# A change to a kernel

A Trainium2 kernel in Tile for eight cores. Each change is traced through the code before it is run; then its result is given, and at the end why.

## The inputs

From the reference program:

~~~python
D_MODEL = 2048
BATCH = 1
SEQ = 256
DEPTH = 1
CONV_CH = D_MODEL // 2
CONV_K = 31
HEAD_DIM = 128
HEADS_PER_GROUP = 4
DILATED_GROUPS = ((128, 1), (512, 4), (2048, 16))
N_GROUPS = len(DILATED_GROUPS)
N_ATTN_HEADS = HEADS_PER_GROUP * N_GROUPS
ATTN_WIDTH = N_ATTN_HEADS * HEAD_DIM
ATTN_OUT_WIDTH = HEADS_PER_GROUP * HEAD_DIM
BAND_BLOCK = 128
OFF_Q = 2 * CONV_CH
OFF_K = OFF_Q + ATTN_WIDTH
OFF_V = OFF_K + ATTN_WIDTH
OFF_G = OFF_V + ATTN_WIDTH
IN_COLS = OFF_G + 2 * D_MODEL
PEER_HEADS = 8
PEER_NKEYS = 128
PEER_EXPERTS = PEER_NKEYS * PEER_NKEYS
PEER_TOPK = 16
PEER_QDIM = 256
PEER_HALF = PEER_QDIM // 2
PEER_CHUNK = 128
EPS = 1e-6
kernel_name = "hybrid_conv_dilatedattn_peer_adaln"
_drawn_inputs = setup_float32
def setup_float32(seed: int = 0) -> dict:
    key = jax.random.key(0)
    ks = jax.random.split(key, 24)
    D, L = D_MODEL, DEPTH
    nrm = lambda k, shape, s: jax.random.normal(k, shape, jnp.float32) * s
    return {
        "x": nrm(ks[0], (BATCH, SEQ, D), 1.0),
        "c": nrm(ks[1], (BATCH, D), 1.0),
        "norm1_g": 1.0 + nrm(ks[2], (L, D), 0.02),
        "norm2_g": 1.0 + nrm(ks[3], (L, D), 0.02),
        "w_ada": nrm(ks[4], (L, D, 6 * D), 0.5 * D ** -0.5),
        "b_ada": nrm(ks[5], (L, 6 * D), 0.01),
        "w_in": nrm(ks[6], (L, D, IN_COLS), D ** -0.5),
        "conv_dw": nrm(ks[7], (L, CONV_K, CONV_CH), CONV_K ** -0.5),
        "conv_db": nrm(ks[8], (L, CONV_CH), 0.01),
        "conv_ln_g": 1.0 + nrm(ks[9], (L, CONV_CH), 0.02),
        "conv_ln_b": nrm(ks[10], (L, CONV_CH), 0.01),
        "w_conv_out": nrm(ks[11], (L, CONV_CH, D), CONV_CH ** -0.5),
        "b_conv_out": nrm(ks[12], (L, D), 0.01),
        "q_norm_g": 1.0 + nrm(ks[13], (L, N_ATTN_HEADS, HEAD_DIM), 0.02),
        "k_norm_g": 1.0 + nrm(ks[14], (L, N_ATTN_HEADS, HEAD_DIM), 0.02),
        "w_attn_o": nrm(ks[15], (L, ATTN_OUT_WIDTH, D), ATTN_OUT_WIDTH ** -0.5),
        "w_out": nrm(ks[16], (L, D, D), D ** -0.5),
        "peer_w_q": nrm(ks[17], (L, D, PEER_HEADS * PEER_QDIM), D ** -0.5),
        "peer_sub_keys": nrm(ks[18], (L, PEER_HEADS, 2, PEER_NKEYS, PEER_HALF), PEER_HALF ** -0.5),
        "peer_w_up": nrm(ks[19], (L, PEER_EXPERTS, D), D ** -0.5),
        "peer_w_down": nrm(ks[20], (L, PEER_EXPERTS, D), PEER_HEADS ** -0.5),
    }
def setup_float32(seed=0):
    import zlib
    import numpy as np
    out = dict(_drawn_inputs(seed))
    spreads = {}
    factors = {'norm1_g': 8.0,
     'norm2_g': 22.509,
     'b_ada': 6.273,
     'conv_db': 35.296,
     'conv_ln_g': 25.219,
     'conv_ln_b': 52.955,
     'b_conv_out': 37.258,
     'q_norm_g': 8.0,
     'k_norm_g': 8.0}
    for name, (base, spread) in spreads.items():
        noise = np.random.default_rng([zlib.crc32(name.encode()), seed]).standard_normal(out[name].shape)
        drawn = base * np.exp(spread * noise) if base else spread * noise
        out[name] = __import__('jax').numpy.asarray(drawn.astype(out[name].dtype))
    for name, factor in factors.items():
        out[name] = (out[name] * factor).astype(out[name].dtype)
    return out
def setup_inputs():
    return {k: jnp.asarray(v).astype(jnp.bfloat16) for k, v in setup_float32(0).items()}
~~~

## The kernel

This version passes the check below. Parts that the changes do not touch are left out, as marked.

~~~python
import contextlib
import concourse.bass as bass
from concourse import mybir
from concourse.masks import make_identity
G8 = [list(range(8))]
E8 = ("core_a", "core_b", "hbm")
F32 = mybir.dt.float32
F16 = mybir.dt.float16
BF = mybir.dt.bfloat16
I32 = mybir.dt.int32
U32 = mybir.dt.uint32
A = mybir.ActivationFunctionType
O = mybir.AluOpType
AX = mybir.AxisListType
EPS = 1e-6
DEPTH = 4
OFF_Q, OFF_K, OFF_V, OFF_G = 2048, 3584, 5120, 6656
def input_shard_spec():
    return {
        "norm2_g": (None, E8),
        "conv_dw": (None, None, E8),
        "conv_db": (None, E8),
# ... lines 23 to 32 left out
    }
def exchange(tc, items):
    with tc.collective(replica_groups=G8, shared_outs=[it[0] for it in items], sems=len(items)) as cc:
        incs = []
        for sem, (o, i, kind, pat) in zip(cc.sems, items):
            incs.append(cc.remote_dma_broadcast_einops(o, i, remote_sem=sem, **{kind: pat}))
        return [cc.wait_inc(sem, inc, acquire=[it[0]]) for sem, inc, it in zip(cc.sems, incs, items)]
def kernel(tc, ins, outs):
    nc = tc.nc
    ET = mybir.EngineType
    with tc.manual_schedule(engines={ET.PE, ET.DVE, ET.Activation, ET.SP}):
        _body(tc, ins, outs)
def _body(tc, ins, outs):
    nc = tc.nc
    V, S, P, T = nc.vector, nc.scalar, nc.gpsimd, nc.tensor
    flight, holds = [], []
    def behind(i, other, why):
        tc.add_manual_dep(i.ins, other.ins.name, mybir.DependencyInfo(mybir.DependencyClass.Sync, mybir.DependencyReason.DATA), reason=why)
    depth = [DEPTH]
    def load(out, in_):
        i = nc.sync.dma_start(out=out, in_=in_)
        if len(flight) >= depth[0]:
            behind(i, flight[-depth[0]], "load depth")
        while holds:
            behind(i, holds.pop(), "exchange first")
        flight.append(i)
    def rsqrt(o, x_, tmp, n):
        V.tensor_single_scalar(tmp[:, 0:n].bitcast(I32), x_.bitcast(I32), 1, op=O.arith_shift_right)
        V.tensor_scalar(o.bitcast(I32), tmp[:, 0:n].bitcast(I32), -1.0, 1597463007.0, op0=O.mult, op1=O.add)
        for _ in range(2):
            V.tensor_tensor(tmp[:, 0:n], o, o, op=O.mult)
            V.scalar_tensor_tensor(tmp[:, 0:n], tmp[:, 0:n], -0.5, x_, op0=O.mult, op1=O.mult)
            V.scalar_tensor_tensor(o, tmp[:, 0:n], 1.5, o, op0=O.add, op1=O.mult)
    out = outs[0]
    with contextlib.ExitStack() as es:
        cst = es.enter_context(tc.sbuf_pool(name="cst", bufs=1))
        big = es.enter_context(tc.sbuf_pool(name="big", bufs=1))
        upp = es.enter_context(tc.sbuf_pool(name="upp", bufs=1))
        act = es.enter_context(tc.sbuf_pool(name="act", bufs=1))
        sm = es.enter_context(tc.sbuf_pool(name="sm", bufs=1))
        ps = es.enter_context(tc.psum_pool(name="ps", bufs=1))
        K = 1024
        def pa(name, bufs=4):
            return ps.tile([128, 512], F32, name=name, tag="a", bufs=bufs)
        def ptr(name, dt=F16):
            return ps.tile([128, 1024], dt, name=name, tag="t", bufs=2)
        def pss(name, shape=(128, 512), dt=F32):
            return ps.tile(list(shape), dt, name=name, tag="s", bufs=2)
        cT = cst.tile([128, 16], BF, name="cT")
        nc.sync.dma_start(out=cT[:], in_=ins["c"][0].rearrange("(p j) -> p j", p=128))
        vecB = cst.tile([34, 128], BF, name="vecB")
# ... lines 84 to 88 left out
        x = act.tile([128, 2, 2048], BF, name="x", offset=0)
        wada = ins["w_ada"][0].rearrange("(p j) n -> p j n", p=128)
        ada = [upp.tile([128, 16, 256], BF, name=f"ada{c}", offset=c * 8 * K) for c in range(5)]
        def load_ada(c):
            for h in range(4):
                load(ada[c][:, h * 4:h * 4 + 4], wada[:, h * 4:h * 4 + 4, bass.ds(pid * 256 + c * 2048, 256)])
        for a_ in range(2):
# ... lines 96 to 99 left out
        vecA = cst.tile([16, 128], BF, name="vecA")
        sdma(out=vecA[:], in_=ins["norm1_g"][0].rearrange("(j p) -> j p", p=128))
        bad = cst.tile([6, 256], BF, name="bad")
# ... lines 103 to 108 left out
        win = ins["w_in"][0].rearrange("(k p) n -> p k n", p=128)
        def load_w(dst, col, w=256, step=4):
            for h in range(0, 16, step):
                load(dst[:, h:h + step], win[:, h:h + step, bass.ds(col, w)])
        wg = big.tile([128, 2, 16, 128], BF, name="wg", offset=0)
        wqk = big.tile([128, 16, 512], BF, name="wqk", offset=8 * K)
        wv = big.tile([128, 16, 256], BF, name="wv", offset=24 * K)
        wgt = big.tile([128, 2, 16, 256], BF, name="wgt", offset=32 * K)
# ... lines 117 to 121 left out
        vecC = cst.tile([8, 128], BF, name="vecC")
# ... lines 123 to 126 left out
        skey = sm.tile([128, 2, 128], BF, name="skey")
# ... lines 128 to 131 left out
        wao = big.tile([128, 4, 256], BF, name="wao", offset=60 * K)
        load(wao[:], ins["w_attn_o"][0].rearrange("(r p) n -> p r n", p=128))
        wco = big.tile([128, 8, 256], BF, name="wco", offset=56 * K)
        for h in range(2):
            load(wco[:, h * 4:h * 4 + 4], ins["w_conv_out"][0].rearrange("(r p) n -> p r n", p=128)[:, h * 4:h * 4 + 4])
        xo = sm.tile([128, 2, 256], BF, name="xo")
# ... lines 138 to 141 left out
        id32 = cst.tile([128, 128], F32, name="id32")
        make_identity(nc, id32[:])
        iota = cst.tile([128, 128], F16, name="iota")
        P.iota(iota[:], pattern=[[1, 128]], base=0, channel_multiplier=0, allow_small_or_imprecise_dtypes=True)
        dist = act.tile([128, 512], I32, name="dist", offset=24 * K)
        P.iota(dist[:].rearrange("p (a b) -> p a b", a=2), pattern=[[128, 2], [-1, 256]], base=0, channel_multiplier=1)
        id16 = cst.tile([128, 128], F16, name="id16")
        V.tensor_copy(id16[:], id32[:])
        idb = cst.tile([128, 128], BF, name="idb")
        V.tensor_copy(idb[:], id32[:])
        ones = cst.tile([128, 128], F32, name="ones")
        V.memset(ones[:], 1.0)
        wrm = cst.tile([128, 512], BF, name="wrm")
        V.memset(wrm[:], 0.5)
        def warm(n):
            pw = pa("pw")
            for _ in range(n):
                T.matmul(pw[:], idb[:], wrm[:], start=True, stop=True)
        u = sm.tile([128, 286], F16, name="u")
        V.memset(u[:, 0:30], 0.0)
        th = sm.tile([128, 16], F32, name="th")
        S.activation(th[:], cT[:], A.Tanh, scale=0.5)
        sc_ = sm.tile([128, 16], F32, name="sc_")
        V.scalar_tensor_tensor(sc_[:], th[:], 1.0, cT[:], op0=O.add, op1=O.mult)
        sil = cst.tile([128, 16, 2], F16, name="sil")
        V.tensor_scalar(sil[:, :, 0], sc_[:], 0.5, None, op0=O.mult)
        V.scalar_tensor_tensor(sil[:, :, 1], sc_[:], 0.5, sil[:, :, 0], op0=O.mult, op1=O.subtract)
        xss = sm.tile([128, 2, 2], F32, name="xss")
        xn = act.tile([128, 2, 2048], F16, name="xn", offset=8 * K)
        xsc = act.tile([128, 2, 1024], F32, name="xsc", offset=16 * K)
        for a_ in range(2):
# ... lines 173 to 175 left out
        xr = sm.tile([128, 2], F32, name="xr")
        xs1 = sm.tile([128, 2], F32, name="xs1")
        rtmp = sm.tile([128, 8], F32, name="rtmp")
# ... lines 179 to 181 left out
        for a_ in range(2):
# ... lines 183 to 185 left out
        for ct in range(2):
            T.transpose(vpa[:, 64 + 6 * ct:70 + 6 * ct], bad[:, ct * 128:(ct + 1) * 128], idb[0:6, 0:6])
        vTA = cst.tile([128, 28], F32, name="vTA")
# ... lines 189 to 192 left out
        mod = cst.tile([128, 6, 2], F32, name="mod")
        def gemv(chs, name):
            n = len(chs)
            gp = pss(name)
            for i, c in enumerate(chs):
                for j in range(16):
                    for ct in range(2):
                        T.matmul(gp[:, (i * 2 + ct) * 2:(i * 2 + ct) * 2 + 2], ada[c][:, j, ct * 128:(ct + 1) * 128],
                                 sil[:, j, :], start=(i == 0 and j == 0 and ct == 0), stop=(j == 15), skip_group_check=True)
            gv = gp[:, 0:4 * n].rearrange("p (c t) -> p c t", t=2)
            c0 = chs[0]
            mv = mod[:, c0:c0 + n, :].rearrange("p a b -> p (a b)")
            V.tensor_copy(mv, gv[:, :, 0])
            V.tensor_tensor(mv, mv, gv[:, :, 1], op=O.add)
            V.tensor_tensor(mod[:, c0:c0 + n, :], mod[:, c0:c0 + n, :], bada[:, c0:c0 + n, :], op=O.add)
# ... lines 208 to 210 left out
        vT = cst.tile([128, 42], F32, name="vT")
        V.tensor_copy(vT[:, 0:34], vps[:, 0:34])
        lnh = cst.tile([128, 2], F32, name="lnh")
        V.tensor_scalar(lnh[:], vT[:, 32:34], 0.5, None, op0=O.mult)
        dg = upp.tile([128, 31, 128], BF, name="dg", offset=48 * K)
        def taps(k0, k1):
            for k in range(k0, k1):
                V.tensor_scalar(dg[:, k, :], idb[:], vT[:, k:k + 1], 0.5, op0=O.mult, op1=O.mult)
        taps(0, 12)
        xT = []
        for q in range(4):
            pt = ps.tile([128, 4, 256], F16, name=f"xT{q}", tag="a", bufs=4)
# ... lines 223 to 226 left out
        m1r = sm.tile([128, 8, 4], F32, name="m1r")
        exchange(tc, [(m1r[:], mod[:, 0:2, :].rearrange("p a b -> p (a b)"), "repeat", "R p f -> S p R f")])
        a1 = sm.tile([128, 16], F32, name="a1")
# ... lines 230 to 232 left out
        hT = act.tile([128, 16, 256], F16, name="hT", offset=16 * K)
# ... lines 234 to 240 left out
        qss = sm.tile([128, 2, 4], F32, name="qss")
        qn = upp.tile([128, 2, 512], F16, name="qn", offset=56 * K)
        vv = sm.tile([128, 2, 256], F16, name="vv")
        sq_ = sm.tile([128, 2, 128], F32, name="sq_")
        qr = sm.tile([128, 2, 4], F32, name="qr")
        pqk = [pa("pqk0"), None]
        def qk(a_, n0, n1):
            for n in range(n0, n1):
                k = korder[n]
                T.matmul(pqk[a_][:], hT[:, k, a_ * 128:(a_ + 1) * 128], wqk[:, k, :], start=(n == 0), stop=(n == 15))
        def qksq(a_):
            for i in range(4):
                S.activation(sq_[:, i % 2, :], pqk[a_][:, i * 128:(i + 1) * 128], A.Square, accum_out=qss[:, a_, i:i + 1])
# ... lines 254 to 259 left out
        msk = act.tile([128, 3, 512], F32, name="msk", offset=26 * K)
        dtmp = act.tile([128, 512], I32, name="dtmp", offset=32 * K)
# ... lines 262 to 267 left out
        bias = upp.tile([128, 2, 256], F32, name="bias", offset=62 * K)
# ... lines 269 to 283 left out
        tg = sm.tile([128, 256], F32, name="tg")
# ... lines 285 to 288 left out
        qkg = cst.tile([128, 2], F32, name="qkg")
        V.scalar_tensor_tensor(qkg[:], vT[:, 38:40], 128.0 ** -0.5, vT[:, 40:42], op0=O.mult, op1=O.mult)
        qkT = act.tile([128, 4, 256], F16, name="qkT", offset=32 * K)
        ptq = [ptr("ptq0"), ptr("ptq1")]
        for a_ in range(2):
# ... lines 294 to 299 left out
        md = sm.tile([128, 8], F32, name="md")
        mdv = md[:].rearrange("p (a j t) -> p a j t", a=2, j=2)
        nm = sm.tile([128, 4], F32, name="nm")
        sb_ = act.tile([128, 4, 256], F32, name="sb_", offset=28 * K)
        pr = upp.tile([128, 4, 256], F16, name="pr", offset=58 * K)
        prT = upp.tile([128, 4, 256], F16, name="prT", offset=60 * K)
        def score(ix):
            a_, j = ix // 2, ix % 2
            p_ = pss(f"psc{ix}")
            T.matmul(p_[:, 0:256], qkT[:, j, a_ * 128:(a_ + 1) * 128], qkT[:, 2 + j, :], start=True, stop=True)
            V.tensor_tensor(sb_[:, ix, :], p_[:, 0:256], bias[:, a_, :], op=O.add)
            V.reduce_max(mdv[:, a_, j, 0:1], sb_[:, ix, :], axis=AX.X)
            V.tensor_scalar(nm[:, ix:ix + 1], mdv[:, a_, j, 0:1], -1.0, None, op0=O.mult)
            S.activation(pr[:, ix, :], sb_[:, ix, :], A.Exp, bias=nm[:, ix:ix + 1], accum_out=mdv[:, a_, j, 1:2])
        def probT(ix):
            a_ = ix // 2
            pt = ptr(f"ptp{ix}")
            for kk in range(a_ + 1):
                T.transpose(pt[:, kk * 128:(kk + 1) * 128], pr[:, ix, kk * 128:(kk + 1) * 128], id16[:])
            S.copy(prT[:, ix, 0:(a_ + 1) * 128], pt[:, 0:(a_ + 1) * 128])
        def attnv(ix):
            a_, j = ix // 2, ix % 2
            for kk in range(a_ + 1):
                T.matmul(po[:, ix * 128:(ix + 1) * 128], prT[:, ix, kk * 128:(kk + 1) * 128], vv[:, kk, j * 128:(j + 1) * 128],
                         start=(kk == 0), stop=(kk == a_))
        tgt = act.tile([128, 4, 256], F32, name="tgt", offset=24 * K)
        pgt = [pa("pgt0"), None]
        def gate(i, ct):
            for k in range(16):
                T.matmul(pgt[i][:, ct * 256:(ct + 1) * 256], wgt[:, i, k, ct * 128:(ct + 1) * 128], hT[:, k, :],
                         start=(k == 0), stop=(k == 15))
        pc = pa("pc")
        def conv(k0, k1):
            for k in range(k0, k1):
                T.matmul(pc[:, 0:256], dg[:, k, :], u[:, k:k + 256], start=(k == 0), stop=(k == 30))
        conv(0, 16)
        score(0)
        score(1)
        conv(16, 31)
        score(2)
        score(3)
        cv = big.tile([128, 2, 256], F32, name="cv", offset=0)
        S.activation(cv[:, 0, :], pc[:, 0:256], A.Identity, bias=vT[:, 31:32])
        S.activation(cv[:, 1, :], pc[:, 0:256], A.Square, bias=vT[:, 31:32])
        mdr = sm.tile([128, 8, 8], F32, name="mdr")
        exchange(tc, [(mdr[:], md[:], "repeat", "R p f -> S p R f")])
        pv = pa("pv")
        def vproj(a_):
            for k in range(16):
                T.matmul(pv[:, a_ * 256:(a_ + 1) * 256], hT[:, k, a_ * 128:(a_ + 1) * 128], wv[:, k, :], start=(k == 0), stop=(k == 15))
        vproj(0)
        pst = pss("pst", (1, 512))
        T.matmul(pst[:], ones[:, 0:1], cv[:].rearrange("p a b -> p (a b)"), start=True, stop=True)
        cst_s = big.tile([1, 512], F32, name="cst_s", offset=2 * K)
        V.tensor_copy(cst_s[:], pst[:])
        str_ = big.tile([8, 512], F32, name="str_", offset=4 * K)
        exchange(tc, [(str_[:], cst_s[:], "repeat", "R p f -> S (R p) f")])
        probT(0)
        probT(1)
        vproj(1)
        S.copy(vv[:].rearrange("p a b -> p (a b)"), pv[:])
        probT(2)
        probT(3)
        po = pa("po")
        for ix in range(4):
            attnv(ix)
        gate(0, 0)
        m6 = mdr[:, 0:6, :].rearrange("p (g b) (c t) -> p g b c t", b=2, t=2)
        M = sm.tile([128, 2, 4], F32, name="M")
        V.tensor_tensor(M[:], m6[:, 0, :, :, 0], m6[:, 1, :, :, 0], op=O.max)
        V.tensor_tensor(M[:], M[:], m6[:, 2, :, :, 0], op=O.max)
        ex = sm.tile([128, 3, 2, 4], F32, name="ex")
# ... lines 372 to 374 left out
        pls = pss("pls")
        for a_ in range(2):
            for t_ in range(2):
                T.matmul(pls[:, a_ * 2 + t_:a_ * 2 + t_ + 1], str_[:, t_ * 256 + a_ * 128:t_ * 256 + (a_ + 1) * 128], ones[0:8, 0:1],
                         start=True, stop=True)
        st = sm.tile([128, 2, 2], F32, name="st")
        V.tensor_scalar(st[:].rearrange("p a b -> p (a b)"), pls[:, 0:4], 1.0 / 1024, None, op0=O.mult)
        m2 = sm.tile([128, 2], F32, name="m2")
        V.tensor_tensor(m2[:], st[:, :, 0], st[:, :, 0], op=O.mult)
        V.tensor_tensor(m2[:], st[:, :, 1], m2[:], op=O.subtract)
        V.tensor_scalar(m2[:], m2[:], 0.0, EPS, op0=O.max, op1=O.add)
        zs = sm.tile([128, 3, 2, 4], F32, name="zs")
        for g in range(3):
            V.tensor_tensor(zs[:, g], ex[:, g], m6[:, g, :, :, 1], op=O.mult)
        zz = sm.tile([128, 2, 4], F32, name="zz")
# ... lines 390 to 392 left out
        fo = sm.tile([128, 4], F32, name="fo")
        V.tensor_tensor(fo[:], ex[:].rearrange("p g b c -> p (g b) c")[:, bass.ds(unit, 1), :].rearrange("p a c -> p (a c)"),
                        zz[:, bass.ds(par, 1), :].rearrange("p a c -> p (a c)"), op=O.mult)
        of = sm.tile([128, 4, 128], F16, name="of")
        for ix in range(4):
            V.tensor_scalar(of[:, ix, :], po[:, ix * 128:(ix + 1) * 128], fo[:, ix:ix + 1], None, op0=O.mult)
        lnr = sm.tile([128, 4], F32, name="lnr")
        rsqrt(lnr[:, 0:2], m2[:], rtmp, 2)
        V.tensor_tensor(lnr[:, 2:4], lnr[:, 0:2], st[:, :, 0], op=O.mult)
        gate(0, 1)
        pot = ptr("pot")
# ... lines 404 to 406 left out
        oT = sm.tile([128, 512], F16, name="oT")
        S.copy(oT[:], pot[:, 0:512])
        orr = act.tile([128, 8, 512], F16, name="orr", offset=8 * K)
        exchange(tc, [(orr[:], oT[:], "repeat", "R p f -> S p R f")])
        wo = big.tile([128, 16, 256], BF, name="wo", offset=48 * K)
        for h in range(4):
            load(wo[:, h * 4:h * 4 + 4], ins["w_out"][0].rearrange("(k p) n -> p k n", p=128)[:, h * 4:h * 4 + 4])
        S.activation(tgt[:, 0:2, :].rearrange("p a b -> p (a b)"), pgt[0][:], A.Tanh, scale=0.5)
        plb = pss("plb")
        for i in range(4):
            T.matmul(plb[:, i * 128:(i + 1) * 128], lnr[:, i:i + 1].to_broadcast([128, 128]), id32[:], start=True, stop=True)
        ln1 = big.tile([128, 256], F32, name="ln1", offset=6 * K)
# ... lines 419 to 421 left out
        ln2 = big.tile([128, 256], F32, name="ln2", offset=7 * K)
        S.activation(ln2[:], ln1[:], A.Tanh)
        uf = sm.tile([128, 256], F16, name="uf")
        V.scalar_tensor_tensor(uf[:], ln2[:], 1.0, ln1[:], op0=O.add, op1=O.mult)
        ur = act.tile([128, 8, 256], F16, name="ur", offset=0)
        exchange(tc, [(ur[:], uf[:], "repeat", "R p f -> S p R f")])
        pgt[1] = pa("pgt1")
        gate(1, 0)
        gate(1, 1)
        S.activation(tgt[:, 2:4, :].rearrange("p a b -> p (a b)"), pgt[1][:], A.Tanh, scale=0.5)
        mg = sm.tile([128, 2, 256], F16, name="mg")
        yc = act.tile([128, 512], F32, name="yc", offset=4 * K)
        ya = act.tile([128, 512], F32, name="ya", offset=6 * K)
        pyc = pa("pyc")
        for ct in range(2):
            sl = slice(ct * 256, (ct + 1) * 256)
            for r in range(8):
                T.matmul(pyc[:, sl], wco[:, r, ct * 128:(ct + 1) * 128], ur[:, r, :], start=(r == 0), stop=(r == 7))
            S.activation(yc[:, sl], pyc[:, sl], A.Identity, bias=vT[:, 36 + ct:37 + ct])
        V.scalar_tensor_tensor(yc[:], tgt[:, 0:2, :].rearrange("p a b -> p (a b)"), 1.0, yc[:], op0=O.add, op1=O.mult)
        osum = sm.tile([128, 2, 512], F16, name="osum")
        o3 = orr[:, 0:6, :].rearrange("p (g b) f -> p g b f", b=2)
        V.tensor_tensor(osum[:], o3[:, 0], o3[:, 1], op=O.add)
        V.tensor_tensor(osum[:], osum[:], o3[:, 2], op=O.add)
        pya = pa("pya")
        for ct in range(2):
            sl = slice(ct * 256, (ct + 1) * 256)
            for h in range(4):
                T.matmul(pya[:, sl], wao[:, h, ct * 128:(ct + 1) * 128],
                         osum[:, h // 2, h % 2 * 256:(h % 2 + 1) * 256], start=(h == 0), stop=(h == 3))
            V.scalar_tensor_tensor(ya[:, sl], tgt[:, 2 + ct, :], 1.0, pya[:, sl], op0=O.add, op1=O.mult)
            V.tensor_tensor(mg[:, ct, :], yc[:, sl], ya[:, sl], op=O.add)
        mr = act.tile([128, 2, 8, 256], F16, name="mr", offset=16 * K)
        arrived = exchange(tc, [(mr[:, ct], mg[:, ct, :], "repeat", "R p f -> S p R f") for ct in range(2)])
        holds.append(arrived[-1])
        wq = sm.tile([128, 16, 256], BF, name="wq", tag="wq")
        for h in range(4):
            load(wq[:, h * 4:h * 4 + 4], ins["peer_w_q"][0].rearrange("(p k) n -> p k n", p=128)[:, h * 4:h * 4 + 4])
        raw = []
        def load_up(q):
            off = (8, 16, 24, 32, 40, 0, 56, 48)[q] * K
            if q in PEQ:
                t = big.tile([128, 2, 2048], BF, name=f"upr{q}", offset=off)
                raw.append(t)
                for i in range(2):
                    for h in range(2):
                        e = q * 2 + i
                        load(t[:, i, h * 1024:(h + 1) * 1024], ins["peer_w_up"][0, e * 128:(e + 1) * 128, h * 1024:(h + 1) * 1024])
                return
            t = big.tile([128, 8, 512], BF, name=f"upr{q}", offset=off)
            raw.append(t)
            for b in range(4):
                load(t[b * 32:(b + 1) * 32], ins["peer_w_up"][0, q * 256:(q + 1) * 256, b * 512:(b + 1) * 512].rearrange("(g e) f -> e g f", g=8))
        upT = []
        PEQ = ()
        def up_turn():
            e = len(upT)
            if e // 2 in PEQ:
                t = upp.tile([128, 16, 128], BF, name=f"upT{e}", offset=e * 4 * K)
                for h in range(2):
                    pt = ptr(f"ptu{e}_{h}", BF)
                    for k in range(8):
                        T.transpose(pt[:, k * 128:(k + 1) * 128], raw[e // 2][:, e % 2, h * 8 + k:2048:16], idb[:])
                    S.copy(t[:, h * 8:h * 8 + 8, :].rearrange("p a b -> p (a b)"), pt[:])
                upT.append([t[:, k, :] for k in range(16)])
                return
            t = upp.tile([128, 8, 4, 32], I32, name=f"upT{e}", offset=e * 4 * K)
            src = raw[e // 2][:, (e % 2) * 4:(e % 2) * 4 + 4, :].rearrange("p g f -> p (g f)").bitcast(I32)
            V.transpose(t[:].rearrange("p c g e -> p g c e"), src.rearrange("p (g i c) -> p g c i", g=4, i=32))
            v = t[:].rearrange("p c g e -> p (c g e)").bitcast(BF).rearrange("p (c n s) -> p c s n", c=8, s=2)
            upT.append([v[:, k // 2, k % 2, :] for k in range(16)])
        load_up(0)
        load_up(1)
        gemv([2, 3, 4], "gp2")
        modr = sm.tile([128, 2, 256], F32, name="modr")
        v2 = sm.tile([128, 2, 2], F32, name="v2")
        V.scalar_tensor_tensor(v2[:, 1], mod[:, 4, :], 1.0, vT[:, 34:36], op0=O.add, op1=O.mult)
        V.tensor_scalar(v2[:, 0], mod[:, 2, :], 0.5, None, op0=O.mult)
        vh = sm.tile([128, 2, 2, 2], F16, name="vh")
        V.tensor_copy(vh[:, 0], v2[:])
        V.tensor_tensor(vh[:, 1], v2[:], vh[:, 0], op=O.subtract)
        warm(4)
        pmb = pss("pmb")
        for i in range(2):
            for ct in range(2):
# ... lines 507 to 511 left out
        for ct in range(2):
            T.matmul(psh[0:1, ct * 128:(ct + 1) * 128], mod[:, 3, ct:ct + 1], id32[:], start=True, stop=True)
        shr = sm.tile([1, 256], F32, name="shr")
        S.copy(shr[:], psh[0:1, 0:256])
        ptm = pa("ptm")
        x1 = sm.tile([128, 2, 256], F32, name="x1")
        xq = act.tile([128, 2, 256], F32, name="xq", offset=10 * K)
        xa = sm.tile([128, 2, 256], F16, name="xa")
        ss = sm.tile([128, 2], F32, name="ss")
        x1q = act.tile([128, 2, 256], F32, name="x1q", offset=6 * K)
        ga2 = act.tile([128, 256], F32, name="ga2", offset=12 * K)
        xoa = act.tile([128, 2, 256], F32, name="xoa", offset=13 * K)
        V.tensor_tensor(ga2[:], modr[:, 0, :], modr[:, 1, :], op=O.mult)
        V.tensor_tensor(xoa[:], xo[:], modr[:, 1, :].unsqueeze(1).to_broadcast([128, 2, 256]), op=O.mult)
        for a_ in range(2):
# ... lines 527 to 536 left out
        sh16 = sm.tile([16, 16], F16, name="sh16")
        S.copy(sh16[:], psh[0:16, 256:272])
        xaT = act.tile([16, 2, 16, 128], F16, name="xaT", offset=8 * K)
        for a_ in range(2):
            pxt = [ps.tile([128, 8, 128], F16, name=f"pxt{a_}{h}", tag="ta"[a_], bufs=(2, 4)[a_]) for h in range(2)]
# ... lines 542 to 545 left out
        ssr = sm.tile([128, 8, 2], F32, name="ssr")
        sh2r = sm.tile([128, 16], F16, name="sh2r")
        xr2 = act.tile([128, 2, 16, 128], F16, name="xr2", offset=0)
        arrived = exchange(tc, [(ssr[:], ss[:], "repeat", "R p f -> S p R f")]
                           + [(xr2[:, a_].rearrange("p k t -> p (k t)"), xaT[:, a_].rearrange("p k t -> p (k t)"),
                               "repeat", "R p f -> S (R p) f") for a_ in range(2)]
                           + [(sh2r[:], sh16[:], "repeat", "R p f -> S (R p) f")])
        skT = cst.tile([128, 2, 128], BF, name="skT")
        skp = ptr("skp", BF)
        for a_ in range(2):
            T.transpose(skp[:, a_ * 128:(a_ + 1) * 128], skey[:, a_, :], idb[:])
        S.copy(skT[:].rearrange("p a b -> p (a b)"), skp[:, 0:256])
        warm(10)
        up_turn()
        up_turn()
        st2 = sm.tile([128, 2], F32, name="st2")
        V.reduce_sum(st2[:], ssr[:].rearrange("p r a -> p a r"), axis=AX.X)
        r2 = sm.tile([128, 2], F32, name="r2")
        V.tensor_scalar(st2[:], st2[:], 1.0 / 2048, EPS, op0=O.mult, op1=O.add)
        rsqrt(r2[:], st2[:], rtmp, 2)
        up_turn()
        pnb = pss("pnb")
        for a_ in range(2):
            T.matmul(pnb[:, a_ * 128:(a_ + 1) * 128], r2[:, a_:a_ + 1].to_broadcast([128, 128]), id32[:], start=True, stop=True)
        warm(4)
        rs = sm.tile([128, 256], F16, name="rs")
        V.tensor_copy(rs[:], pnb[:, 0:256])
        h2 = act.tile([128, 16, 258], F16, name="h2", offset=24 * K)
# ... lines 574 to 582 left out
        x1h = sm.tile([128, 2, 256], F16, name="x1h")
        x1l = sm.tile([128, 2, 256], F16, name="x1l")
        qT = sm.tile([128, 2, 256], F16, name="qT")
        qb = sm.tile([128, 2], F32, name="qb")
# ... lines 587 to 592 left out
        sc = act.tile([128, 4, 128], F32, name="sc", offset=12 * K)
        psc = pa("pscore")
        for a_ in range(2):
# ... lines 596 to 599 left out
        ga = act.tile([128, 16, 256], F16, name="ga", offset=16 * K)
        ub = sm.tile([128, 16], F32, name="ub")
        def up(e):
            p_ = pa(f"pu{e}")
            for k in range(16):
                T.matmul(p_[:, 0:257], upT[e][k], h2[:, k, 0:257], start=(k == 0), stop=(k == 15))
            S.copy(ub[:, e:e + 1], p_[:, 256:257])
            S.activation(ga[:, e, :], p_[:, 0:256], A.Gelu, bias=ub[:, e:e + 1])
        ada.append(sm.tile([128, 16, 256], BF, name="ada5", tag="wq"))
        load_ada(5)
        sct = sm.tile([128, 2, 128], F32, name="sct")
        tv = sm.tile([128, 4, 16], F32, name="tv")
        ti = sm.tile([128, 4, 16], U32, name="ti")
# ... lines 613 to 627 left out
        tf = sm.tile([128, 4, 16], F16, name="tf")
        V.tensor_copy(tf[:], ti[:])
        lst = act.tile([16, 3, 256], F16, name="lst", offset=14 * K)
        cand = act.tile([128, 2, 16, 16], F32, name="cand", offset=8 * K)
        cdt = act.tile([128, 2, 256], F32, name="cdt", offset=10 * K)
        top = sm.tile([128, 2, 16], F32, name="top")
        ci = sm.tile([128, 2, 16], U32, name="ci")
        for a_ in range(2):
# ... lines 636 to 638 left out
        for a_ in range(2):
            V.max(top[:, a_, 0:8], cf[a_])
        for a_ in range(2):
            V.match_replace(out=cdt[:, a_], in_to_replace=top[:, a_, 0:8], in_values=cf[a_], imm_value=-3e38)
        for a_ in range(2):
            V.max(top[:, a_, 8:16], cdt[:, a_])
        ee = sm.tile([128, 2, 16], F32, name="ee")
        e2 = sm.tile([128, 2, 16], F32, name="e2")
        es_ = sm.tile([128, 2], F32, name="es_")
        V.tensor_tensor(ee[:], top[:], top[:, :, 0:1].to_broadcast([128, 2, 16]), op=O.subtract)
        S.activation(ee[:], ee[:], A.Tanh, scale=0.5)
        for a_ in range(2):
# ... lines 651 to 654 left out
        cij = sm.tile([128, 2, 2, 16], U32, name="cij")
        V.tensor_single_scalar(cij[:, 0], ci[:], 4, op=O.logical_shift_right)
        V.tensor_single_scalar(cij[:, 1], ci[:], 15, op=O.bitwise_and)
        cfl = sm.tile([128, 2, 32], F16, name="cfl")
        V.tensor_copy(cfl[:], cij[:].rearrange("p i a k -> p i (a k)"))
        oh = sm.tile([128, 2, 32, 16], F16, name="oh")
        ef = sm.tile([128, 2, 32], F32, name="ef")
# ... lines 662 to 664 left out
        pk = sm.tile([128, 3, 2, 16], F16, name="pk")
# ... lines 666 to 684 left out
        lr = sm.tile([128, 3, 32], F16, name="lr")
# ... lines 686 to 689 left out
        lrf = sm.tile([128, 3, 32], F32, name="lrf")
        V.tensor_copy(lrf[:], lr[:])
        oh1 = upp.tile([128, 32, 128], F16, name="oh1", offset=0)
        oh2 = upp.tile([128, 32, 128], F16, name="oh2", offset=8 * K)
        gs = upp.tile([128, 8, 16, 32], F16, name="gs", offset=16 * K)
        gr = upp.tile([128, 8, 16, 32], F16, name="gr", offset=24 * K)
        osq = sm.tile([128, 2, 4, 128], F16, name="osq")
        def onehots(q):
            for t in range(q * 4, q * 4 + 4):
                V.tensor_scalar(oh1[:, t, :], iota[:], lrf[:, 0, t:t + 1], lrf[:, 2, t:t + 1], op0=O.is_equal, op1=O.mult)
                if q in (0, 1, 2, 7):
                    S.activation(osq[:, q % 2, t % 4, :], iota[:], A.Square, scale=-1.0, bias=lrf[:, 1, t:t + 1])
                else:
                    (P if q in (3, 4, 5, 6) else V).tensor_scalar(oh2[:, t, :], iota[:], lrf[:, 1, t:t + 1], None, op0=O.is_equal)
            if q in (0, 1, 2, 7):
                S.activation(oh2[:, q * 4:q * 4 + 4, :].rearrange("p a b -> p (a b)"), osq[:, q % 2].rearrange("p a b -> p (a b)"),
                             A.Relu, scale=-1.0, bias=ones[:, 0:1])
        qorder = (0, 3, 1, 4, 2, 5, 7, 6)
        def outer(n):
            q = qorder[n]
            p_ = pss(f"pG{q}")
            for i in range(4):
                T.matmul(p_[:, i * 128:(i + 1) * 128], oh2[:, q * 4 + i, :], oh1[:, q * 4 + i, :], start=True, stop=True)
            dst = gs[:, :, :, q * 4:q * 4 + 4].rearrange("p s n t -> p t (s n)")
            if n % 2:
                V.tensor_copy(dst, p_[:].rearrange("p (t n) -> p t n", t=4))
            else:
                S.copy(dst, p_[:].rearrange("p (t n) -> p t n", t=4))
        onehots(0)
        onehots(3)
        up(7)
        onehots(1)
        up_turn()
        up(8)
        onehots(4)
        onehots(2)
        up_turn()
        up(9)
        onehots(5)
# ... lines 729 to 731 left out
        onehots(7)
        up_turn()
        up(11)
        outer(2)
        outer(3)
        onehots(6)
        up_turn()
        up(12)
        outer(4)
# ... lines 741 to 745 left out
        exchange(tc, [(gr[:].rearrange("p s n t -> p s (n t)"), gs[:].rearrange("p s n t -> p s (n t)"), "rearrange", "R P S F -> S P R F")])
# ... lines 747 to 751 left out
        idg = sm.tile([128, 2, 128], F16, name="idg")
        for ct in range(2):
            S.activation(idg[:, ct, :], id32[:], A.Identity, scale=mod[:, 5, ct:ct + 1])
        wd = []
        for q in range(8):
            t = big.tile([128, 2, 2048], BF, name=f"wd{q}", offset=(8, 16, 24, 32, 40, 0, 56, 48)[q] * K)
            for i in range(2):
                e = q * 2 + i
                for h in range(2):
                    load(t[:, i, h * 1024:(h + 1) * 1024], ins["peer_w_down"][0, e * 128:(e + 1) * 128, h * 1024:(h + 1) * 1024])
                wd.append(t[:, i, :])
        for a_ in range(2):
            for h in range(2):
                v = ga[:, h * 8:h * 8 + 8, a_ * 128:(a_ + 1) * 128].rearrange("p e (r t) -> p e r t", r=4)
                V.tensor_tensor(v, v, gr[:, a_ * 4:a_ * 4 + 4, h * 8:h * 8 + 8, :].rearrange("p r e t -> p e r t"), op=O.mult)
# ... lines 767 to 770 left out
        for c, (t0, n) in enumerate(chunks):
            o_ = (0, 4, 6)[c]
            sp.append(upp.tile([128, 2, 8, n], F16, name=f"sp{c}", offset=(32 + o_) * K))
            rp.append(upp.tile([128, 2, 8, n], F16, name=f"rp{c}", offset=(40 + o_) * K))
            fr.append(upp.tile([n, 8, 256], BF, name=f"fr{c}", offset=(48 + 4 * c) * K))
        def scatter(c, cts):
            exchange(tc, [(rp[c][:, ct], sp[c][:, ct], "rearrange", "R P S F -> S P R F") for ct in cts])
        pf = {}
        def begin(c):
            t0, n = chunks[c]
            pf[c] = pss(f"pf{c}")
            for l, v in enumerate((x1h, x1l)):
                T.matmul(pf[c][0:n, 0:256], id16[:, t0 % 128:t0 % 128 + n], v[:, t0 // 128, :], start=(l == 0), stop=False, skip_group_check=True)
        def finish(c):
            t0, n = chunks[c]
            for ct in range(2):
                for r in range(8):
                    T.matmul(pf[c][0:n, ct * 128:(ct + 1) * 128], rp[c][:, ct, r, :], idg[:, ct, :], start=False, stop=(r == 7), skip_group_check=True)
            fs = sm.tile([n, 256], BF, name=f"fs{c}")
            V.tensor_copy(fs[:], pf[c][0:n, 0:256])
            exchange(tc, [(fr[c][:], fs[:], "repeat", "R p f -> S p R f")])
            nc.sync.dma_start(out=out[0][t0:t0 + n, :].rearrange("p (r f) -> p r f", r=8), in_=fr[c][:])
        def evac(k, o_, i_):
            if k % 2:
                V.tensor_copy(o_, i_)
            else:
                S.copy(o_, i_)
# ... lines 798 to 828 left out
~~~

## The check

Each version is built for the chip and then run in the instruction-level simulator with its race detector on. The run must end, and the outputs must be finite and agree with the reference within bounds. A version can fail by a data race, a semaphore race, a deadlock, NaN or inf, wrong values, a read of memory that it has not written, or a refusal by the build. The simulator fills memory that was never written with NaN and refuses most reads of bytes that still belong to an earlier tile. Tile gives a tile its slot at its first write; tiles of one tag take their slots in the order in which the code first writes them, while other ready work may be reordered; a deadlock over slots is found when the kernel is built. The race detector takes semaphore waits and drains, with what follows from them, as order. Queue order serves between TensorE's matmuls and transposes, except in the row-tile case below; on another engine it does not order a compute instruction's write after an earlier compute instruction's read, whatever the distance. It also counts as data races, when nothing orders them, two engines on one PSUM bank and 32-partition quadrant, reads included; two matmuls from different row tiles of one tiling mode into one bank and quadrant; and two Pool instructions in which different Q7 cores both read or both write the same 16 partitions, the cores being counted from each operand's start partition. A wait on an engine's compute instruction covers its earlier compute instructions. Most reads of SBUF or PSUM bytes last written under another tensor's name are refused, padding included.

## Change 1, to the kernel above

~~~diff
--- before.py
+++ after.py
@@ -332,38 +332,38 @@
         def conv(k0, k1):
             for k in range(k0, k1):
                 T.matmul(pc[:, 0:256], dg[:, k, :], u[:, k:k + 256], start=(k == 0), stop=(k == 30))
-        conv(0, 16)
-        score(0)
-        score(1)
-        conv(16, 31)
-        score(2)
-        score(3)
-        cv = big.tile([128, 2, 256], F32, name="cv", offset=0)
-        S.activation(cv[:, 0, :], pc[:, 0:256], A.Identity, bias=vT[:, 31:32])
-        S.activation(cv[:, 1, :], pc[:, 0:256], A.Square, bias=vT[:, 31:32])
-        mdr = sm.tile([128, 8, 8], F32, name="mdr")
-        exchange(tc, [(mdr[:], md[:], "repeat", "R p f -> S p R f")])
         pv = pa("pv")
         def vproj(a_):
             for k in range(16):
                 T.matmul(pv[:, a_ * 256:(a_ + 1) * 256], hT[:, k, a_ * 128:(a_ + 1) * 128], wv[:, k, :], start=(k == 0), stop=(k == 15))
+        conv(0, 6)
+        score(0)
+        score(1)
+        conv(6, 31)
+        cv = big.tile([128, 2, 256], F32, name="cv", offset=0)
+        S.activation(cv[:, 0, :], pc[:, 0:256], A.Identity, bias=vT[:, 31:32])
+        S.activation(cv[:, 1, :], pc[:, 0:256], A.Square, bias=vT[:, 31:32])
+        score(2)
+        score(3)
+        probT(0)
+        probT(1)
         vproj(0)
+        mdr = sm.tile([128, 8, 8], F32, name="mdr")
+        exchange(tc, [(mdr[:], md[:], "repeat", "R p f -> S p R f")])
         pst = pss("pst", (1, 512))
         T.matmul(pst[:], ones[:, 0:1], cv[:].rearrange("p a b -> p (a b)"), start=True, stop=True)
         cst_s = big.tile([1, 512], F32, name="cst_s", offset=2 * K)
         V.tensor_copy(cst_s[:], pst[:])
         str_ = big.tile([8, 512], F32, name="str_", offset=4 * K)
         exchange(tc, [(str_[:], cst_s[:], "repeat", "R p f -> S (R p) f")])
-        probT(0)
-        probT(1)
+        probT(2)
+        probT(3)
         vproj(1)
         S.copy(vv[:].rearrange("p a b -> p (a b)"), pv[:])
-        probT(2)
-        probT(3)
+        gate(0, 0)
         po = pa("po")
         for ix in range(4):
             attnv(ix)
-        gate(0, 0)
         m6 = mdr[:, 0:6, :].rearrange("p (g b) (c t) -> p g b c t", b=2, t=2)
         M = sm.tile([128, 2, 4], F32, name="M")
         V.tensor_tensor(M[:], m6[:, 0, :, :, 0], m6[:, 1, :, :, 0], op=O.max)
@@ -372,17 +372,6 @@
         for g in range(3):
             V.tensor_tensor(ex[:, g], m6[:, g, :, :, 0], M[:], op=O.subtract)
         S.activation(ex[:], ex[:], A.Exp)
-        pls = pss("pls")
-        for a_ in range(2):
-            for t_ in range(2):
-                T.matmul(pls[:, a_ * 2 + t_:a_ * 2 + t_ + 1], str_[:, t_ * 256 + a_ * 128:t_ * 256 + (a_ + 1) * 128], ones[0:8, 0:1],
-                         start=True, stop=True)
-        st = sm.tile([128, 2, 2], F32, name="st")
-        V.tensor_scalar(st[:].rearrange("p a b -> p (a b)"), pls[:, 0:4], 1.0 / 1024, None, op0=O.mult)
-        m2 = sm.tile([128, 2], F32, name="m2")
-        V.tensor_tensor(m2[:], st[:, :, 0], st[:, :, 0], op=O.mult)
-        V.tensor_tensor(m2[:], st[:, :, 1], m2[:], op=O.subtract)
-        V.tensor_scalar(m2[:], m2[:], 0.0, EPS, op0=O.max, op1=O.add)
         zs = sm.tile([128, 3, 2, 4], F32, name="zs")
         for g in range(3):
             V.tensor_tensor(zs[:, g], ex[:, g], m6[:, g, :, :, 1], op=O.mult)
@@ -396,10 +385,20 @@
         of = sm.tile([128, 4, 128], F16, name="of")
         for ix in range(4):
             V.tensor_scalar(of[:, ix, :], po[:, ix * 128:(ix + 1) * 128], fo[:, ix:ix + 1], None, op0=O.mult)
+        pls = pss("pls")
+        for a_ in range(2):
+            for t_ in range(2):
+                T.matmul(pls[:, a_ * 2 + t_:a_ * 2 + t_ + 1], str_[:, t_ * 256 + a_ * 128:t_ * 256 + (a_ + 1) * 128], ones[0:8, 0:1],
+                         start=True, stop=True)
+        st = sm.tile([128, 2, 2], F32, name="st")
+        V.tensor_scalar(st[:].rearrange("p a b -> p (a b)"), pls[:, 0:4], 1.0 / 1024, None, op0=O.mult)
+        m2 = sm.tile([128, 2], F32, name="m2")
+        V.tensor_tensor(m2[:], st[:, :, 0], st[:, :, 0], op=O.mult)
+        V.tensor_tensor(m2[:], st[:, :, 1], m2[:], op=O.subtract)
+        V.tensor_scalar(m2[:], m2[:], 0.0, EPS, op0=O.max, op1=O.add)
         lnr = sm.tile([128, 4], F32, name="lnr")
         rsqrt(lnr[:, 0:2], m2[:], rtmp, 2)
         V.tensor_tensor(lnr[:, 2:4], lnr[:, 0:2], st[:, :, 0], op=O.mult)
-        gate(0, 1)
         pot = ptr("pot")
         for ix in range(4):
             a_, j = ix // 2, ix % 2
@@ -408,9 +407,7 @@
         S.copy(oT[:], pot[:, 0:512])
         orr = act.tile([128, 8, 512], F16, name="orr", offset=8 * K)
         exchange(tc, [(orr[:], oT[:], "repeat", "R p f -> S p R f")])
-        wo = big.tile([128, 16, 256], BF, name="wo", offset=48 * K)
-        for h in range(4):
-            load(wo[:, h * 4:h * 4 + 4], ins["w_out"][0].rearrange("(k p) n -> p k n", p=128)[:, h * 4:h * 4 + 4])
+        gate(0, 1)
         S.activation(tgt[:, 0:2, :].rearrange("p a b -> p (a b)"), pgt[0][:], A.Tanh, scale=0.5)
         plb = pss("plb")
         for i in range(4):
@@ -424,35 +421,14 @@
         uf = sm.tile([128, 256], F16, name="uf")
         V.scalar_tensor_tensor(uf[:], ln2[:], 1.0, ln1[:], op0=O.add, op1=O.mult)
         ur = act.tile([128, 8, 256], F16, name="ur", offset=0)
-        exchange(tc, [(ur[:], uf[:], "repeat", "R p f -> S p R f")])
+        arrived = exchange(tc, [(ur[:], uf[:], "repeat", "R p f -> S p R f")])
         pgt[1] = pa("pgt1")
         gate(1, 0)
         gate(1, 1)
         S.activation(tgt[:, 2:4, :].rearrange("p a b -> p (a b)"), pgt[1][:], A.Tanh, scale=0.5)
-        mg = sm.tile([128, 2, 256], F16, name="mg")
-        yc = act.tile([128, 512], F32, name="yc", offset=4 * K)
-        ya = act.tile([128, 512], F32, name="ya", offset=6 * K)
-        pyc = pa("pyc")
-        for ct in range(2):
-            sl = slice(ct * 256, (ct + 1) * 256)
-            for r in range(8):
-                T.matmul(pyc[:, sl], wco[:, r, ct * 128:(ct + 1) * 128], ur[:, r, :], start=(r == 0), stop=(r == 7))
-            S.activation(yc[:, sl], pyc[:, sl], A.Identity, bias=vT[:, 36 + ct:37 + ct])
-        V.scalar_tensor_tensor(yc[:], tgt[:, 0:2, :].rearrange("p a b -> p (a b)"), 1.0, yc[:], op0=O.add, op1=O.mult)
-        osum = sm.tile([128, 2, 512], F16, name="osum")
-        o3 = orr[:, 0:6, :].rearrange("p (g b) f -> p g b f", b=2)
-        V.tensor_tensor(osum[:], o3[:, 0], o3[:, 1], op=O.add)
-        V.tensor_tensor(osum[:], osum[:], o3[:, 2], op=O.add)
-        pya = pa("pya")
-        for ct in range(2):
-            sl = slice(ct * 256, (ct + 1) * 256)
-            for h in range(4):
-                T.matmul(pya[:, sl], wao[:, h, ct * 128:(ct + 1) * 128],
-                         osum[:, h // 2, h % 2 * 256:(h % 2 + 1) * 256], start=(h == 0), stop=(h == 3))
-            V.scalar_tensor_tensor(ya[:, sl], tgt[:, 2 + ct, :], 1.0, pya[:, sl], op0=O.add, op1=O.mult)
-            V.tensor_tensor(mg[:, ct, :], yc[:, sl], ya[:, sl], op=O.add)
-        mr = act.tile([128, 2, 8, 256], F16, name="mr", offset=16 * K)
-        arrived = exchange(tc, [(mr[:, ct], mg[:, ct, :], "repeat", "R p f -> S p R f") for ct in range(2)])
+        wo = big.tile([128, 16, 256], BF, name="wo", offset=48 * K)
+        for h in range(4):
+            load(wo[:, h * 4:h * 4 + 4], ins["w_out"][0].rearrange("(k p) n -> p k n", p=128)[:, h * 4:h * 4 + 4])
         holds.append(arrived[-1])
         wq = sm.tile([128, 16, 256], BF, name="wq", tag="wq")
         for h in range(4):
@@ -490,8 +466,6 @@
             V.transpose(t[:].rearrange("p c g e -> p g c e"), src.rearrange("p (g i c) -> p g c i", g=4, i=32))
             v = t[:].rearrange("p c g e -> p (c g e)").bitcast(BF).rearrange("p (c n s) -> p c s n", c=8, s=2)
             upT.append([v[:, k // 2, k % 2, :] for k in range(16)])
-        load_up(0)
-        load_up(1)
         gemv([2, 3, 4], "gp2")
         modr = sm.tile([128, 2, 256], F32, name="modr")
         v2 = sm.tile([128, 2, 2], F32, name="v2")
@@ -500,7 +474,6 @@
         vh = sm.tile([128, 2, 2, 2], F16, name="vh")
         V.tensor_copy(vh[:, 0], v2[:])
         V.tensor_tensor(vh[:, 1], v2[:], vh[:, 0], op=O.subtract)
-        warm(4)
         pmb = pss("pmb")
         for i in range(2):
             for ct in range(2):
@@ -513,16 +486,44 @@
             T.matmul(psh[0:1, ct * 128:(ct + 1) * 128], mod[:, 3, ct:ct + 1], id32[:], start=True, stop=True)
         shr = sm.tile([1, 256], F32, name="shr")
         S.copy(shr[:], psh[0:1, 0:256])
+        ga2 = act.tile([128, 256], F32, name="ga2", offset=12 * K)
+        xoa = act.tile([128, 2, 256], F32, name="xoa", offset=13 * K)
+        V.tensor_tensor(ga2[:], modr[:, 0, :], modr[:, 1, :], op=O.mult)
+        V.tensor_tensor(xoa[:], xo[:], modr[:, 1, :].unsqueeze(1).to_broadcast([128, 2, 256]), op=O.mult)
+        mg = sm.tile([128, 2, 256], F16, name="mg")
+        yc = act.tile([128, 512], F32, name="yc", offset=4 * K)
+        ya = act.tile([128, 512], F32, name="ya", offset=6 * K)
+        osum = sm.tile([128, 2, 512], F16, name="osum")
+        o3 = orr[:, 0:6, :].rearrange("p (g b) f -> p g b f", b=2)
+        V.tensor_tensor(osum[:], o3[:, 0], o3[:, 1], op=O.add)
+        V.tensor_tensor(osum[:], osum[:], o3[:, 2], op=O.add)
+        pya = pa("pya")
+        for ct in range(2):
+            sl = slice(ct * 256, (ct + 1) * 256)
+            for h in range(4):
+                T.matmul(pya[:, sl], wao[:, h, ct * 128:(ct + 1) * 128],
+                         osum[:, h // 2, h % 2 * 256:(h % 2 + 1) * 256], start=(h == 0), stop=(h == 3))
+            V.scalar_tensor_tensor(ya[:, sl], tgt[:, 2 + ct, :], 1.0, pya[:, sl], op0=O.add, op1=O.mult)
+        pyc = pa("pyc")
+        for ct in range(2):
+            sl = slice(ct * 256, (ct + 1) * 256)
+            for r in range(8):
+                T.matmul(pyc[:, sl], wco[:, r, ct * 128:(ct + 1) * 128], ur[:, r, :], start=(r == 0), stop=(r == 7))
+            S.activation(yc[:, sl], pyc[:, sl], A.Identity, bias=vT[:, 36 + ct:37 + ct])
+            V.scalar_tensor_tensor(yc[:, sl], tgt[:, ct, :], 1.0, yc[:, sl], op0=O.add, op1=O.mult)
+            V.tensor_tensor(mg[:, ct, :], yc[:, sl], ya[:, sl], op=O.add)
+        mr = act.tile([128, 2, 8, 256], F16, name="mr", offset=16 * K)
+        arrived = exchange(tc, [(mr[:, ct], mg[:, ct, :], "repeat", "R p f -> S p R f") for ct in range(2)])
+        holds.append(arrived[-1])
+        load_up(0)
+        load_up(1)
+        warm(10)
         ptm = pa("ptm")
         x1 = sm.tile([128, 2, 256], F32, name="x1")
         xq = act.tile([128, 2, 256], F32, name="xq", offset=10 * K)
         xa = sm.tile([128, 2, 256], F16, name="xa")
         ss = sm.tile([128, 2], F32, name="ss")
         x1q = act.tile([128, 2, 256], F32, name="x1q", offset=6 * K)
-        ga2 = act.tile([128, 256], F32, name="ga2", offset=12 * K)
-        xoa = act.tile([128, 2, 256], F32, name="xoa", offset=13 * K)
-        V.tensor_tensor(ga2[:], modr[:, 0, :], modr[:, 1, :], op=O.mult)
-        V.tensor_tensor(xoa[:], xo[:], modr[:, 1, :].unsqueeze(1).to_broadcast([128, 2, 256]), op=O.mult)
         for a_ in range(2):
             for i, k in enumerate([0, 2, 4, 6, 8, 10, 12, 14, 1, 3, 5, 7, 9, 11, 13, 15]):
                 T.matmul(ptm[:, a_ * 256:(a_ + 1) * 256], mr[:, k % 2, k // 2, a_ * 128:(a_ + 1) * 128], wo[:, k, :],
@@ -557,12 +558,12 @@
         S.copy(skT[:].rearrange("p a b -> p (a b)"), skp[:, 0:256])
         warm(10)
         up_turn()
-        up_turn()
         st2 = sm.tile([128, 2], F32, name="st2")
         V.reduce_sum(st2[:], ssr[:].rearrange("p r a -> p a r"), axis=AX.X)
         r2 = sm.tile([128, 2], F32, name="r2")
         V.tensor_scalar(st2[:], st2[:], 1.0 / 2048, EPS, op0=O.mult, op1=O.add)
         rsqrt(r2[:], st2[:], rtmp, 2)
+        up_turn()
         up_turn()
         pnb = pss("pnb")
         for a_ in range(2):
@@ -691,8 +692,8 @@
         V.tensor_copy(lrf[:], lr[:])
         oh1 = upp.tile([128, 32, 128], F16, name="oh1", offset=0)
         oh2 = upp.tile([128, 32, 128], F16, name="oh2", offset=8 * K)
-        gs = upp.tile([128, 8, 16, 32], F16, name="gs", offset=16 * K)
-        gr = upp.tile([128, 8, 16, 32], F16, name="gr", offset=24 * K)
+        gs = upp.tile([128, 2, 8, 16, 16], F16, name="gs", offset=16 * K)
+        gr = upp.tile([128, 2, 8, 16, 16], F16, name="gr", offset=24 * K)
         osq = sm.tile([128, 2, 4, 128], F16, name="osq")
         def onehots(q):
             for t in range(q * 4, q * 4 + 4):
@@ -704,36 +705,42 @@
             if q in (0, 1, 2, 7):
                 S.activation(oh2[:, q * 4:q * 4 + 4, :].rearrange("p a b -> p (a b)"), osq[:, q % 2].rearrange("p a b -> p (a b)"),
                              A.Relu, scale=-1.0, bias=ones[:, 0:1])
-        qorder = (0, 3, 1, 4, 2, 5, 7, 6)
+        qorder = (0, 3, 1, 2, 4, 5, 7, 6)
         def outer(n):
             q = qorder[n]
             p_ = pss(f"pG{q}")
             for i in range(4):
                 T.matmul(p_[:, i * 128:(i + 1) * 128], oh2[:, q * 4 + i, :], oh1[:, q * 4 + i, :], start=True, stop=True)
-            dst = gs[:, :, :, q * 4:q * 4 + 4].rearrange("p s n t -> p t (s n)")
+            dst = gs[:, q // 4, :, :, q % 4 * 4:q % 4 * 4 + 4].rearrange("p s n t -> p t (s n)")
             if n % 2:
                 V.tensor_copy(dst, p_[:].rearrange("p (t n) -> p t n", t=4))
             else:
                 S.copy(dst, p_[:].rearrange("p (t n) -> p t n", t=4))
+        def half(u):
+            exchange(tc, [(gr[:, u].rearrange("p s n t -> p s (n t)"), gs[:, u].rearrange("p s n t -> p s (n t)"), "rearrange", "R P S F -> S P R F")])
+        def weigh(u, a_, h):
+            v = ga[:, h * 8:h * 8 + 8, a_ * 128:(a_ + 1) * 128].rearrange("p e (r u t) -> p u e r t", r=4, u=2)[:, u]
+            V.tensor_tensor(v, v, gr[:, u, a_ * 4:a_ * 4 + 4, h * 8:h * 8 + 8, :].rearrange("p r e t -> p e r t"), op=O.mult)
         onehots(0)
         onehots(3)
         up(7)
         onehots(1)
         up_turn()
         up(8)
+        onehots(2)
+        up_turn()
+        up(9)
         onehots(4)
-        onehots(2)
-        up_turn()
-        up(9)
-        onehots(5)
         up(10)
         outer(0)
         outer(1)
-        onehots(7)
+        onehots(5)
         up_turn()
         up(11)
         outer(2)
         outer(3)
+        half(0)
+        onehots(7)
         onehots(6)
         up_turn()
         up(12)
@@ -743,7 +750,7 @@
         up(13)
         outer(6)
         outer(7)
-        exchange(tc, [(gr[:].rearrange("p s n t -> p s (n t)"), gs[:].rearrange("p s n t -> p s (n t)"), "rearrange", "R P S F -> S P R F")])
+        half(1)
         while len(upT) < 16:
             up_turn()
         up(14)
@@ -760,10 +767,13 @@
                 for h in range(2):
                     load(t[:, i, h * 1024:(h + 1) * 1024], ins["peer_w_down"][0, e * 128:(e + 1) * 128, h * 1024:(h + 1) * 1024])
                 wd.append(t[:, i, :])
-        for a_ in range(2):
-            for h in range(2):
-                v = ga[:, h * 8:h * 8 + 8, a_ * 128:(a_ + 1) * 128].rearrange("p e (r t) -> p e r t", r=4)
-                V.tensor_tensor(v, v, gr[:, a_ * 4:a_ * 4 + 4, h * 8:h * 8 + 8, :].rearrange("p r e t -> p e r t"), op=O.mult)
+        weigh(0, 0, 0)
+        weigh(1, 0, 0)
+        weigh(0, 0, 1)
+        weigh(1, 0, 1)
+        for h in range(2):
+            for u_ in range(2):
+                weigh(u_, 1, h)
         S.copy(x1h[:], x1[:])
         V.tensor_tensor(x1l[:], x1[:], x1h[:], op=O.subtract)
         chunks = [(0, 128), (128, 64), (192, 64)]
~~~

### Trace

1. Hunks in order.
- Conv/score hunk: `conv(0, 6)`/`conv(6, 31)`. The two `cv` activations go before `score(2)`. `probT`, `vproj` and the md exchange are moved. `gate(0, 0)` goes before `po`. Touches PSUM tags a, s, t and `cv`.
- `pls`/`st`/`m2` go from before `zs` to after `of`. Tag s.
- `gate(0, 1)` and the `wo` loads go behind the `orr` exchange. Touches `pgt[0]` and big 48K.
- The `ur` exchange result goes into `holds`. The `mg`/`yc`/`ya`/`osum`/`pya`/`pyc`/`mr` block goes below `shr`, with `pya` now before `pyc`.
- `load_up(0)`, `load_up(1)` go behind `mr`. `warm(4)` becomes `warm(10)`, later.
- `ga2` and `xoa` (act 12K, 13K) go from below `x1q` to above `osum`.
- One `up_turn` slides down past `rsqrt`.
- `gs`/`gr` become [128, 2, 8, 16, 16]. `qorder`, `dst`, `half` and `weigh` are changed or new, with a split exchange.

2. Tag a, four slots, first writes in the printed code: `pc`, `pv`, `pgt0`, `po`, `pgt1`, `pya`, `pyc`, `pw`, `ptm`. Does `gate(0, 0)` find a slot? When `pgt0` is first written, `pc` has been read by the two `cv` activations. `pv` has its reader `S.copy(vv...)` just above.
`po` frees after `of`, and `pgt0` after its Tanh. `pgt1` then comes, and `pya`/`pyc` have readers right behind them. No reader of a needed slot stands behind the new writer on its own queue. No circle in this tag.

3. Tag s, two slots: `psc0`, `psc1`, `psc2`, `psc3`, `pst`, `pls`, `plb`, `gp2`, `pmb`. Each `psc` is freed by `V.tensor_tensor(sb_[:, ix, :], p_...)`, `pst` by `cst_s` and `pls` by `st`. `st` now comes after `of` on VectorE, and `plb` needs `lnr`, which follows it. Order holds. The tag of `psh` lies in a left-out line.
Tag t: `ptp0`..`ptp3` each free through `S.copy(prT...)`. ScalarE sees `cv`, exp 2, exp 3, then the copies, and `pr` 0 and 1 come earlier. That closes.

4. `conv`: does the accumulation group survive the split at 6? k=0 has start, k=30 has stop, and `score(0)` writes another tile, hence another bank. 6+25=31 taps, all present.

5. `cv` at big 0..2K, `cst_s` 2K..4K, `str_` 4K..8K: all on `wg` (0..8K). The uses of `wg` lie in left-out lines; the conv input `u` is complete before the first tap, so nothing printed suggests a later use. `cv` now comes before scores 2 and 3, which do not touch big.

6. `wo` is 16*256*2 = 8 KiB at 48K..56K, and `wgt` ends at 32K+16K = 48K. `wco` starts at 56K. The loads are issued before `holds.append`, so only the first `wq` load waits for `ur`. That arrival needs `uf`, from `ln1` and `plb`, none of which needs `wq` or SP work behind it. The second hold is taken by the first `load_up(0)` load, after `mr`. `mr` needs `wco`, `wao` and `ada`, all loaded earlier. No circle on SP.

7. The `ga2`/`xoa` move: which bytes lie there? The lines:
`orr = act.tile([128, 8, 512], F16, name="orr", offset=8 * K)`: 8*512*2 = 8 KiB, at act 8K..16K.
`ga2 = act.tile([128, 256], F32, name="ga2", offset=12 * K)`: 1 KiB, at 12K..13K.
`xoa = act.tile([128, 2, 256], F32, name="xoa", offset=13 * K)`: 2 KiB, at 13K..15K.
Both lie inside `orr`. One row of `orr` is 1 KiB, so `ga2` covers row 4, and `xoa` rows 5 and 6.

8. Is `orr` still wanted at that point? Its readers are
`V.tensor_tensor(osum[:], o3[:, 0], o3[:, 1], op=O.add)` and `V.tensor_tensor(osum[:], osum[:], o3[:, 2], op=O.add)`, with `o3 = orr[:, 0:6, :]`. `o3[:, 2]` is rows 4 and 5, exactly the overwritten bytes. Before the change both adds stood above `ga2`. After it, `V.tensor_tensor(ga2[:], ...)` and `V.tensor_tensor(xoa[:], ...)` stand above them, on the same engine.

9. What does Tile do with this? A tile gets its place at its first write, and the release of `orr` depends on all of its accessors, the two `osum` adds included. So the `ga2` write must wait for the release of `orr`, and that release waits for adds which follow `ga2` on VectorE.
Could the adds be moved ahead? `tc.manual_schedule(engines={ET.PE, ET.DVE, ET.Activation, ET.SP})` names VectorE, so by its name that queue keeps the written order. Pool is the only compute engine left out, and none of these four instructions is on it. Hence `ga2` waits for `osum`, which is queued behind `ga2`: a circle over space, found at build. Were VectorE free to reorder, the adds could go first and the circle would vanish; that is the doubt.

10. Would the scheduler place `ga2` over a live `orr` instead? Then the read of rows 4 and 5 would meet another tensor's bytes, a refusal by the simulator. The release rule makes this the weaker reading.

11. `yc` 4K..6K and `ya` 6K..8K lie beside `ur` (0..4K), so no overlap. `xq` at 10K..12K and `x1q` at 6K..8K keep their place after `ptm` is named, behind `osum` and `ya`'s readers. `mr` at 16K..24K lies on `hT`, whose last readers are the `gate(1, ...)` matmuls, earlier. Per-half `yc` arithmetic takes `tgt[:, ct, :]`, 256 wide, matching `sl`.

12. `gs`/`gr`: 2*8*16*16*2 = 8 KiB each, as before, at 16K and 24K. `dst` for q=0: half 0, columns 0..3; q=3: half 0, 12..15; q=6: half 1, 8..11. In (s n), s steps 256 and n steps 16, so 16*16 = 256 merges. `qorder` 0, 3, 1, 2 fills half 0 before `half(0)`; 4, 5, 7, 6 fills half 1 before `half(1)`. Each q has its `onehots` earlier: 2 before `up(9)`, 4 before `up(10)`, 5 before `up(11)`, 7 and 6 before `up(12)`. The `outer(4)` and `outer(5)` calls are partly left out.

13. `weigh`: 128 tokens split as r=4, u=2, t=16. Slice [:, u] gives p e r t = [128, 8, 4, 16], and `gr` gives [128, 4, 8, 16] rearranged to the same. Source rank a_*4+r owns 32 tokens, half u the u-th 16. All eight (u, a_, h) combinations occur once. Values agree.

14. The shifted `up_turn` keeps its count, and its VectorE transpose writes `upT`, not `rtmp` or `st2`. Harmless.

15. Weighing: the one fault that follows from printed lines is `ga2`/`xoa` claiming bytes of `orr` ahead of `orr`'s readers on a queue held in written order. It would be met at build, before any value exists. The forecast is a deadlock over space; the remaining doubt is whether VectorE's order is really fixed or whether the tile is placed anyway.

Verdict before the run: it deadlocks (chance of passing: 10 in 100).

### Result

The version deadlocked.

~~~text
concourse.bass_interp.DeadlockException: Deadlock detected!
Tile ga2_986 (needed by I-988, InstTensorTensor from kernel.py::491) is waiting for a slot of tag 'offset=12288 bytes=1024 bufs=1 align_bytes=32' of pool 'act' (bufs=1); live tiles on the bytes of that tag's free slots: orr_780.
If tiles on the same bytes must be live at the same time, give one of them other bytes, for example with offset= or a larger ring window.
Core 0, ins I-989, InstTensorTensor from kernel.py::492 deadlocked waiting for instruction I-988, InstTensorTensor from kernel.py::491 to start in instruction I-989
Core 0, ins I-994, InstTensorTensor from kernel.py::498 deadlocked waiting for instruction I-989, InstTensorTensor from kernel.py::492 to start in instruction I-994
Core 0, ins I-995, InstTensorTensor from kernel.py::499 deadlocked waiting for instruction I-994, InstTensorTensor from kernel.py::498 to complete in instruction I-995
Core 0, ins I-997, InstMatmult from kernel.py::504 deadlocked waiting for instruction I-995, InstTensorTensor from kernel.py::499 to complete in instruction I-997
Core 0, ins I-998, InstMatmult from kernel.py::504 deadlocked waiting for instruction I-995, InstTensorTensor from kernel.py::499 to complete in instruction I-998
Core 0, ins I-998, InstMatmult from kernel.py::504 deadlocked waiting for instruction I-997, InstMatmult from kernel.py::504 to start in instruction I-998
Core 0, ins I-999, InstMatmult from kernel.py::504 deadlocked waiting for instruction I-998, InstMatmult from kernel.py::504 to start in instruction I-999
Core 0, ins I-1000, InstMatmult from kernel.py::504 deadlocked waiting for instruction I
~~~

## Trying a fix

Steps 7 to 9 found it. In the message, `ga2_986`, needed by I-988, waits for the bytes of `orr_780`; I-989 follows it and holds back I-994 and I-995, the two `osum` adds.

~~~diff
--- before.py
+++ after.py
@@ -487,8 +487,4 @@
         shr = sm.tile([1, 256], F32, name="shr")
         S.copy(shr[:], psh[0:1, 0:256])
-        ga2 = act.tile([128, 256], F32, name="ga2", offset=12 * K)
-        xoa = act.tile([128, 2, 256], F32, name="xoa", offset=13 * K)
-        V.tensor_tensor(ga2[:], modr[:, 0, :], modr[:, 1, :], op=O.mult)
-        V.tensor_tensor(xoa[:], xo[:], modr[:, 1, :].unsqueeze(1).to_broadcast([128, 2, 256]), op=O.mult)
         mg = sm.tile([128, 2, 256], F16, name="mg")
         yc = act.tile([128, 512], F32, name="yc", offset=4 * K)
@@ -498,4 +494,8 @@
         V.tensor_tensor(osum[:], o3[:, 0], o3[:, 1], op=O.add)
         V.tensor_tensor(osum[:], osum[:], o3[:, 2], op=O.add)
+        ga2 = act.tile([128, 256], F32, name="ga2", offset=12 * K)
+        xoa = act.tile([128, 2, 256], F32, name="xoa", offset=13 * K)
+        V.tensor_tensor(ga2[:], modr[:, 0, :], modr[:, 1, :], op=O.mult)
+        V.tensor_tensor(xoa[:], xo[:], modr[:, 1, :].unsqueeze(1).to_broadcast([128, 2, 256]), op=O.mult)
         pya = pa("pya")
         for ct in range(2):
~~~

Both printed readers of `orr` now precede `ga2` and `xoa` on VectorE, so its release no longer depends on later work there. The inputs `modr` and `xo` are ready by then, and the later users of both tiles keep their order. No byte or PSUM slot is added. What remains is a fault hidden behind the first, in the moved exchanges, the two holds or the halves of `gr`, or in left-out lines; the recount shows none. Chance of passing: 86 in 100.

The patched version passed the check.

The pass confirms that placing both `osum` adds ahead of the two writes breaks the circle, and no second fault showed; the patched version was not run on a chip. It cures the fault and gives up only computing `ga2` and `xoa` before the adds. That `modr` is ready and later users keep their order rests partly on left-out lines. Offsets on `sb_` (28K..32K), last printed in the scores, would likely keep the early place.

## Why change 1 failed

The deciding rule has two halves: a tile gets its bytes at its first write, as the check states, and only once earlier holders of those bytes are released, as the message shows. The written order on VectorE comes from `tc.manual_schedule`, which lists `ET.DVE`. In the kernel before change 1 the offsets `12 * K` and `13 * K` were safe because `ga2` and `xoa` were written after both adds.

On a chip. The build stops while the instructions are being ordered, so no program exists and nothing reaches a chip.

The trace in hindsight. The forecast was right. Steps 7 to 9 decided it.

Step 1 is false on `wo`: its loads already stood behind the `orr` exchange, and the change moves them behind the `ur` exchange and `gate(1, 1)`. Step 5 is false in "`str_` 4K..8K": [8, 512] F32 is 2 KiB per partition, so 4K..6K, with `ln1` and `ln2` above it. Step 8 is false in "exactly the overwritten bytes": rows 4 and 5 are 12K..14K, while `ga2` and `xoa` overwrite 12K..15K, in rows 4 to 6.

The first result settles step 9's doubt, VectorE's order being fixed, and rules out step 10's alternative of placing `ga2` over a live `orr`. Step 5 on the uses of `wg`, step 3 on `psh` and step 12 on `outer(5)` touched left-out lines. The patched version passed, so the rest of the change held no second fault that the check sees.

To carry over. When a change moves the first write of a tile with a fixed `offset=` earlier, work out its byte range and look for a tile on those bytes whose last readers now come later on the same in-order queue.
